# A change to a kernel

A Trainium2 kernel in Tile for eight cores. Each change is traced through the code before it is run; then its result is given, and at the end why.

## The inputs

From the reference program:

~~~python
D_MODEL = 1024
BATCH = 1
SEQ = 1024
DEPTH = 1
N_MIXERS = 2
CHUNK = 64
NORM_EPS = 1e-6
ML_HEADS = 4
ML_QK_DIM = D_MODEL // (2 * ML_HEADS)
ML_V_DIM = D_MODEL // ML_HEADS
ML_QK_WIDTH = ML_HEADS * ML_QK_DIM
ML_V_WIDTH = ML_HEADS * ML_V_DIM
ML_PROJ = 2 * ML_QK_WIDTH + 2 * ML_V_WIDTH + 2 * ML_HEADS
ML_GATE_CAP = 15.0
GDN_K_HEADS = 8
GDN_V_HEADS = 16
GDN_HEAD_DIM = 128
GDN_KEY_WIDTH = GDN_K_HEADS * GDN_HEAD_DIM
GDN_VAL_WIDTH = GDN_V_HEADS * GDN_HEAD_DIM
GDN_CONV_DIM = 2 * GDN_KEY_WIDTH + GDN_VAL_WIDTH
GDN_CONV_WIDTH = 4
GDN_PROJ = GDN_CONV_DIM + GDN_VAL_WIDTH + 2 * GDN_V_HEADS
D_FF = ((8 * D_MODEL + 3 * 256 - 1) // (3 * 256)) * 256
N_ML_LAYERS = (DEPTH + N_MIXERS - 1) // N_MIXERS
N_GDN_LAYERS = DEPTH // N_MIXERS
kernel_name = 'hybrid_mlstm_gdn_adaln_block'
_drawn_inputs = setup_float32
def setup_float32(seed: int = 0) -> dict:
    key = jax.random.key(0)
    ks = jax.random.split(key, 20)
    f32 = jnp.float32
    def nrm(k, shape, scale):
        return jax.random.normal(k, shape, f32) * scale
    x = nrm(ks[0], (BATCH, SEQ, D_MODEL), 1.0)
    c = nrm(ks[1], (BATCH, D_MODEL), 1.0)
    ada_w = nrm(ks[2], (DEPTH, D_MODEL, 6 * D_MODEL), 0.5 * D_MODEL ** -0.5)
    ada_b = nrm(ks[3], (DEPTH, 6 * D_MODEL), 0.02)
    ml_w_in = nrm(ks[4], (N_ML_LAYERS, D_MODEL, ML_PROJ), D_MODEL ** -0.5)
    i_bias = nrm(ks[5], (N_ML_LAYERS, ML_HEADS), 0.1)
    f_bias = jnp.linspace(3.0, 6.0, ML_HEADS, dtype=f32)[None, :] + nrm(ks[6], (N_ML_LAYERS, ML_HEADS), 0.1)
    ml_b_if = jnp.concatenate([i_bias, f_bias], axis=-1)
    ml_norm_w = 1.0 + nrm(ks[7], (N_ML_LAYERS, ML_V_WIDTH), 0.02)
    ml_w_out = nrm(ks[8], (N_ML_LAYERS, ML_V_WIDTH, D_MODEL), ML_V_WIDTH ** -0.5)
    gdn_w_in = nrm(ks[9], (N_GDN_LAYERS, D_MODEL, GDN_PROJ), D_MODEL ** -0.5)
    gdn_conv_w = nrm(ks[10], (N_GDN_LAYERS, GDN_CONV_WIDTH, GDN_CONV_DIM), GDN_CONV_WIDTH ** -0.5)
    gdn_a_log = jnp.log(jax.random.uniform(ks[11], (N_GDN_LAYERS, GDN_V_HEADS), f32, 1.0, 16.0))
    dt = jnp.exp(jax.random.uniform(ks[12], (N_GDN_LAYERS, GDN_V_HEADS), f32,
                                    math.log(1e-3), math.log(1e-1)))
    gdn_dt_bias = dt + jnp.log(-jnp.expm1(-dt))
    gdn_norm_w = 1.0 + nrm(ks[13], (N_GDN_LAYERS, GDN_HEAD_DIM), 0.02)
    gdn_w_out = nrm(ks[14], (N_GDN_LAYERS, GDN_VAL_WIDTH, D_MODEL), GDN_VAL_WIDTH ** -0.5)
    ffn_w_gate_up = nrm(ks[15], (DEPTH, D_MODEL, 2 * D_FF), D_MODEL ** -0.5)
    ffn_w_down = nrm(ks[16], (DEPTH, D_FF, D_MODEL), D_FF ** -0.5)
    final_norm_w = 1.0 + nrm(ks[17], (D_MODEL,), 0.02)
    return {'x': x, 'c': c, 'ada_w': ada_w, 'ada_b': ada_b,
            'ml_w_in': ml_w_in, 'ml_b_if': ml_b_if, 'ml_norm_w': ml_norm_w, 'ml_w_out': ml_w_out,
            'gdn_w_in': gdn_w_in, 'gdn_conv_w': gdn_conv_w, 'gdn_a_log': gdn_a_log,
            'gdn_dt_bias': gdn_dt_bias, 'gdn_norm_w': gdn_norm_w, 'gdn_w_out': gdn_w_out,
            'ffn_w_gate_up': ffn_w_gate_up, 'ffn_w_down': ffn_w_down, 'final_norm_w': final_norm_w}
def setup_float32(seed=0):
    import zlib
    import numpy as np
    out = dict(_drawn_inputs(seed))
    spreads = {}
    factors = {}
    for name, (base, spread) in spreads.items():
        noise = np.random.default_rng([zlib.crc32(name.encode()), seed]).standard_normal(out[name].shape)
        drawn = base * np.exp(spread * noise) if base else spread * noise
        out[name] = jnp.asarray(drawn.astype(out[name].dtype))
    for name, factor in factors.items():
        out[name] = (out[name] * factor).astype(out[name].dtype)
    return out
def setup_inputs():
    return {k: jnp.asarray(v).astype(jnp.bfloat16) for k, v in setup_float32(0).items()}
~~~

## The kernel

This version passes the check below.

~~~python
import concourse.bass as bass
import concourse.tile as tile
from concourse import mybir
from concourse.libnrt import PhysicalAddress, get_dma_mask_from_physical, logical_to_physical_core_id
from concourse.masks import make_identity, make_upper_triangular
from concourse.kernels.custom_comms.mesh import tile_mesh_allgather_device, tile_mesh_alltoall_device
from concourse.kernels.custom_comms.operand import DstId, remote_transfer
AF = mybir.ActivationFunctionType
OP = mybir.AluOpType
F32 = mybir.dt.float32
BF = mybir.dt.bfloat16
AX = mybir.AxisListType
ALL = ("core_a", "core_b", "hbm")
GROUPS = [list(range(8))]
P = 128
KT = 8
EPS = 1e-6
FF = 2816
FH = FF // 2
NJ = FH // P
OC = ((0, 320), (320, 640), (640, 896), (896, 1024))
EARLY = ("ada", "wqk", "mine", "wv", "wo", "M", "cmg", "mi", "qT", "kT", "Ed", "v_sb", "zeros", "xn", "wg", "kw", "F", "qs")
def input_shard_spec():
    return {
        "ada_w": (None, ALL, None),
        "c": (None, ALL),
        "x": (None, ALL, None),
    }
def route(arm, rank):
    lg = arm.logical % 128
    src = arm.pa.phys
    dst = logical_to_physical_core_id(lg - lg % 8 + rank, arm.node_id_4 & 1, trn_type="TRN2")
    pa = PhysicalAddress.from_phys(dst)
    mask = get_dma_mask_from_physical(src, dst)
    return DstId(rid=pa.rid, pnc=pa.pnc), mask
def after(tc, ins, other, sync=True):
    cls = mybir.DependencyClass.Sync if sync else mybir.DependencyClass.NoSync
    tc.add_manual_dep(ins.ins, other.ins.name, mybir.DependencyInfo(cls, mybir.DependencyReason.DATA),
                      reason="order")
class Ordered:
    def __init__(self, tc, eng):
        self.tc, self.eng, self.ordered, self.last = tc, eng, False, None
    def _run(self, ins):
        if self.ordered and self.last is not None:
            after(self.tc, ins, self.last, sync=False)
        self.last = ins
        return ins
    def __getattr__(self, name):
        fn = getattr(self.eng, name)
        return lambda *a, **k: self._run(fn(*a, **k))
class Scalar(Ordered):
    def __init__(self, tc):
        super().__init__(tc, tc.nc.scalar)
        self.load, self.since = None, []
    def table(self, name):
        load = self.eng.preload_act_table_set(name)
        for one in self.since:
            after(self.tc, load, one, sync=False)
        if self.load is not None:
            after(self.tc, load, self.load, sync=False)
        self.load, self.since = load, []
    def _run(self, ins):
        after(self.tc, ins, self.load, sync=False)
        self.since.append(ins)
        return super()._run(ins)
class Loads:
    def __init__(self, tc):
        self.tc, self.last = tc, None
    def __call__(self, out, in_, hold=None):
        ins = self.tc.nc.sync.dma_start(out, in_)
        if self.last is not None:
            after(self.tc, ins, self.last, sync=False)
        if hold is not None:
            after(self.tc, ins, hold)
        self.last = ins
        return ins
def kernel(tc, ins, outs):
    nc = tc.nc
    out = outs[0]
    x = ins["x"][0]
    act = Scalar(tc)
    ve = Ordered(tc, nc.vector)
    pe = Ordered(tc, nc.tensor)
    load = Loads(tc)
    w_in = ins["ml_w_in"][0].rearrange("(k p) n -> p k n", p=P)
    with tc.tile_pool(name="const", bufs=1) as const, \
         tc.tile_pool(name="work", bufs=2) as work, \
         tc.psum_pool(name="psa", bufs=4) as psa, \
         tc.psum_pool(name="psw", bufs=4) as psw:
        early_cm = tc.tile_pool(name="early", bufs=1)
        early = early_cm.__enter__()
        def T_(shape, dt, name, pool=None):
            return (pool or (early if name in EARLY or name[:2] in ("pt", "hT", "E_") else const)).tile(
                shape, dt, name=name)
        ccol = T_([P, 1], BF, "ccol")
        nc.scalar.dma_start(ccol[:], ins["c"].rearrange("o p -> p o"))
        xown = T_([P, 1024], BF, "xown")
        load(xown[:], x)
        ada = T_([P, 6144], BF, "ada")
        load(ada[:, 0:2048], ins["ada_w"][0][:, 0:2048])
        wo = T_([P, KT, 1024], BF, "wo")
        pid = nc.sync.partition_id()
        hd = pid // 2
        fh = (pid % 2) * FH
        adab = T_([56, P], BF, "adab")
        load(adab[0:48, :], ins["ada_b"][0].rearrange("(c p) -> c p", p=P))
        load(adab[48:56, :], ins["ml_norm_w"][0].rearrange("(c p) -> c p", p=P))
        wg = T_([P, KT, 8], BF, "wg")
        load(wg[:], w_in[:, :, 3072:3080])
        bif = T_([P, 8], BF, "bif")
        load(bif[:], ins["ml_b_if"][:].partition_broadcast(P))
        wqk = T_([P, KT, P], BF, "wqk")
        wv = T_([P, KT, P], BF, "wv")
        load(wqk[:], w_in[:, :, bass.ds(hd * 128 + (pid % 2) * 512, 128)])
        idb = T_([P, P], BF, "idb")
        make_identity(nc, idb[:])
        act.table("natural_log_exp_and_others")
        epsc = T_([P, 1], F32, "epsc")
        ve.memset(epsc[:], EPS)
        def rsqrt(o, i, bias=0.0):
            act.activation(o, i, AF.Ln, bias=bias)
            act.activation(o, o, AF.Exp, scale=-0.5)
        mhalf = T_([P, 4], F32, "mhalf")
        nc.gpsimd.memset(mhalf[:], -0.5)
        def pool_rsqrt(o):
            nc.gpsimd.tensor_tensor(o, o, mhalf[:, 0:o.free_size()], OP.pow)
        cc_ = T_([P, 1], F32, "cc_")
        ve.tensor_scalar(cc_[:], ccol[:], -1.0, 80.0, OP.mult, OP.min)
        ce = T_([P, 1], F32, "ce")
        act.activation(ce[:], cc_[:], AF.Exp)
        ve.tensor_scalar(ce[:], ce[:], 1.0, None, OP.add)
        ve.reciprocal(ce[:], ce[:])
        cact = T_([P, 1], BF, "cact")
        ve.tensor_tensor(cact[:], ccol[:], ce[:], OP.mult)
        ve.ordered = pe.ordered = True
        bps = psa.tile([P, 56], BF, name="bps", tag="a")
        pe.transpose(bps[:], adab[:], idb[:56, :56])
        b8 = T_([P, 48], F32, "b8")
        ve.tensor_scalar(b8[:], bps[:, 0:48], 0.125, None, OP.mult)
        for lo in (8, 32):
            ve.tensor_scalar(b8[:, lo:lo + 8], b8[:, lo:lo + 8], 0.125, None, OP.add)
        nwh = T_([P, 8], F32, "nwh")
        ve.tensor_scalar(nwh[:], bps[:, 48:56], 0.5, None, OP.mult)
        sq = work.tile([P, 1024], BF, name="sq")
        r1 = T_([P, 1], F32, "r1")
        act.activation(sq[:], xown[:], AF.Square, scale=1.0 / 32.0, accum_out=r1[:])
        rsqrt(r1[:], r1[:], epsc[:])
        xn = T_([P, 1024], BF, "xn")
        ve.tensor_scalar(xn[:], xown[:], r1[:], None, OP.mult)
        def mod_part(lo, hi):
            n = hi - lo
            mps = psa.tile([P, n], F32, name=f"mps{lo}", tag="a")
            for q in range(n):
                pe.matmul(mps[:, q:q + 1], ada[:, (lo + q) * P:(lo + q + 1) * P], cact[:],
                                 start=True, stop=True)
            mp = T_([P, n], F32, f"mp{lo}")
            return mp, ve.tensor_tensor(mp[:], mps[:], b8[:, lo:hi], OP.add)
        def mod_sum(mall, lo, hi):
            ms = T_([P, hi - lo], F32, f"ms{lo}")
            ve.tensor_reduce(ms[:], mall[:].rearrange("p r f -> p f r"), AX.X, OP.add)
            return ms
        mp1, mp1_done = mod_part(0, 16)
        mall1 = T_([P, 8, 16], F32, "mall1")
        tile_mesh_allgather_device(tc, mall1[:], mp1[:], "R p f -> S p R f", replica_groups=GROUPS)
        load(wv[:], w_in[:, :, bass.ds(pid * 128 + 1024, 128)], mp1_done)
        def warm(n, src):
            junk = psa.tile([P, 256], F32, name="junk", tag="a")
            for _ in range(n):
                pe.matmul(junk[:, 0:src.free_size()], idb[:], src, start=True, stop=True)
        warm(3, xown[:, 0:256])
        tps = [psa.tile([P, 4, P], BF, name=f"tp{c}", tag="a") for c in range(2)]
        for q in range(KT):
            k = (0, 2, 1, 3)[q // 2] * 2 + q % 2
            pe.transpose(tps[k // 2 % 2][:, k // 4 * 2 + k % 2, :], xn[:, k * P:(k + 1) * P], idb[:])
        warm(8, xn[:, 0:256])
        ms1 = mod_sum(mall1, 0, 16)
        sh1 = ms1[:, 0:8]
        sc1 = ms1[:, 8:16]
        hc = [T_([P, 2, P], BF, f"hc{c}") for c in range(4)]
        hT = [T_([P, 8, 2, P], BF, f"hT{c}") for c in range(4)]
        for c in range(4):
            for k2 in range(2):
                k = 2 * c + k2
                if c % 2 == 0:
                    ve.tensor_scalar(hc[c][:, k2, :], tps[0][:, c + k2, :], sc1[:, k:k + 1], sh1[:, k:k + 1],
                                            OP.mult, OP.add)
                else:
                    act.activation(hc[c][:, k2, :], tps[1][:, c - 1 + k2, :], AF.Identity, bias=sh1[:, k:k + 1],
                                   scale=sc1[:, k:k + 1])
        triu = T_([P, P], F32, "triu")
        make_upper_triangular(nc, triu[:])
        onesf = T_([P, P], F32, "onesf")
        ve.memset(onesf[:], 1.0)
        mg = T_([P, 8, 3], F32, "mg")
        ga = T_([P, 8, 3], F32, "ga")
        with tc.collective(replica_groups=GROUPS, shared_outs=[t[:] for t in hT] + [ga[:]], sems=5,
                           stream="pieces") as cc:
            def piece(c):
                inc = cc.remote_dma_broadcast_einops(hT[c][:].rearrange("p r k t -> p r (k t)"),
                                                     hc[c][:].rearrange("p k t -> p (k t)"),
                                                     remote_sem=cc.sems[c], repeat="R p f -> S p R f")
                cc.wait_inc(cc.sems[c], inc, acquire=[hT[c][:]])
            for c in range(3):
                piece(c)
            mp_ = [psw.tile([P, 512], F32, name="mp_", tag="w") for _ in range(2)]
            def project(ks):
                for k in ks:
                    for hf in range(2):
                        pe.matmul(mp_[hf][:], wqk[:, k, :], hT[k // 2][:, 4 * hf:4 * hf + 4, k % 2, :],
                                  start=(k == 0), stop=(k == KT - 1))
            gp = psa.tile([P, 8], F32, name="gp", tag="a")
            for k in range(KT):
                pe.matmul(gp[:], hc[k // 2][:, k % 2, :], wg[:, k, :], start=(k == 0), stop=(k == KT - 1))
            warm(10, xn[:, 0:256])
            z = T_([P, 8], F32, "z")
            ve.tensor_tensor(z[:], gp[:], bif[:], OP.add)
            ve.tensor_scalar(z[:], z[:], 2.0 / 15.0, 80.0, OP.mult, OP.min)
            act.activation(z[:], z[:], AF.Exp)
            ve.tensor_scalar(z[:], z[:], 1.0, None, OP.add)
            ve.reciprocal(z[:], z[:])
            ve.tensor_scalar(z[:], z[:], -30.0, 15.0, OP.mult, OP.add)
            L = T_([P, 4], F32, "L")
            act.activation(L[:], z[:, 4:8], AF.Exp, scale=-1.0)
            act.activation(L[:], L[:], AF.Ln, bias=1.0)
            lp = psa.tile([P, 2, 4], F32, name="lp", tag="a")
            pe.matmul(lp[:, 0, :], triu[:], L[:], start=True, stop=True)
            pe.matmul(lp[:, 1, :], onesf[:], L[:], start=True, stop=True)
            mgv = mg[:].rearrange("p (h i) c -> p h i c", i=2)
            ve.tensor_tensor(mgv[:, :, :, 0], z[:, 0:4].unsqueeze(2).to_broadcast([P, 4, 2]),
                             lp[:, 0, :].unsqueeze(2).to_broadcast([P, 4, 2]), OP.add)
            for q in range(2):
                mg_done = ve.tensor_copy(mgv[:, :, :, q + 1], lp[:, q, :].unsqueeze(2).to_broadcast([P, 4, 2]))
            load(wo[:, 0:2, :], w_in[:, 0:2, 2048:3072], mg_done)
            load(ada[:, 2048:4096], ins["ada_w"][0][:, 2048:4096])
            ig = cc.remote_dma_broadcast_einops(ga[:], mg[:], remote_sem=cc.sems[4], rearrange="R p S t -> S p R t")
            cc.wait_inc(cc.sems[4], ig, acquire=[ga[:]])
            piece(3)
            sent = nc.cur_bb.bb.instructions
            last_piece = [i for i in sent if "RemoteDMABroadcast" in type(i).__name__][-1]
        act.ordered = True
        zeros = T_([P, 512], F32, "zeros")
        nc.gpsimd.memset(zeros[:], 0.0)
        off = T_([P, 9], F32, "off")
        ve.memset(off[:, 0:1], 0.0)
        ve.tensor_tensor_scan(off[:, 1:9], zeros[:, 0:8], ga[:, :, 2], 0.0, OP.add, OP.add)
        gcol = T_([P, 8], F32, "gcol")
        gcol_done = ve.tensor_tensor(gcol[:], ga[:, :, 0], off[:, 0:8], OP.add)
        em = T_([P, 8], F32, "em")
        ve.tensor_tensor(em[:], ga[:, :, 1], off[:, 0:8], OP.add)
        cmask = T_([P, P], F32, "cmask")
        nc.gpsimd.memset(cmask[:], 0.0)
        nc.gpsimd.affine_select(out=cmask[:], in_=cmask[:], compare_op=OP.is_ge, fill=1e30,
                                base=0, pattern=[[1, P]], channel_multiplier=-1)
        idf = T_([P, P], F32, "idf")
        make_identity(nc, idf[:])
        cmg = T_([P, 8, P], F32, "cmg")
        for hf in range(2):
            nc.gpsimd.tensor_tensor(cmg[:, 4 * hf:4 * hf + 4, :], cmask[:].unsqueeze(1).to_broadcast([P, 4, P]),
                                    gcol[:, 4 * hf:4 * hf + 4].unsqueeze(2).to_broadcast([P, 4, P]), OP.subtract)
        M = T_([P, 1024], F32, "M")
        mi = T_([P, 8, P], F32, "mi")
        wsc = T_([P, 4], F32, "wsc")
        m511 = M[:, 511:512]
        def gate_rows(hf):
            gr = psa.tile([P, 512], F32, name="gr", tag="a")
            for b in range(4):
                pe.matmul(gr[:, b * P:(b + 1) * P], gcol[:, 4 * hf + b:4 * hf + b + 1].to_broadcast([P, P]), idf[:],
                          start=True, stop=True)
            ve.tensor_tensor_scan(M[:, hf * 512:(hf + 1) * 512], zeros[:], gr[:], m511 if hf else 0.0, OP.max, OP.max)
        def masked(hf):
            hs = slice(4 * hf, 4 * hf + 4)
            Mh = M[:, hf * 512:(hf + 1) * 512].rearrange("p (a b) -> p a b", a=4)
            ve.tensor_tensor(cmg[:, hs, :], cmg[:, hs, :], Mh, OP.add)
        project(range(0, 6))
        gate_rows(0)
        project(range(6, KT))
        mine = T_([P, 1024], BF, "mine")
        qT = T_([P, 1024], BF, "qT")
        kT = T_([P, 1024], BF, "kT")
        act.activation(mine[:, 0:512], mp_[0][:], AF.Copy, scale=128.0 ** -0.25)
        mine_done = ve.tensor_scalar(mine[:, 512:1024], mp_[1][:], 128.0 ** -0.25, None, OP.mult)
        masked(0)
        ve.tensor_scalar(wsc[:], gcol[:, 0:4], m511, None, OP.subtract)
        gate_rows(1)
        masked(1)
        def behind(cc):
            tc.add_manual_dep(cc.barrier_signals[0], last_piece.name,
                              mybir.DependencyInfo(mybir.DependencyClass.NoSync, mybir.DependencyReason.DATA),
                              reason="order")
        with tc.collective(replica_groups=GROUPS, shared_outs=[qT[:], kT[:]], sems=4,
                           alternate_barrier_sems=True) as cc:
            behind(cc)
            for arm in tc.SwitchCoreId([mybir.EngineType.Pool], n=128):
                rank = arm.logical % 8
                own, mask0 = route(arm, rank)
                mate, mask1 = route(arm, rank ^ 1)
                assert mask0 == mask1 == 0xFFFF
                for hf in range(2):
                    sl = slice(hf * 512, (hf + 1) * 512)
                    dst = (qT, kT)[rank % 2][:, sl]
                    cc.remote_dma_fused([remote_transfer(
                        dst_ids=[own, mate], dma_engine_mask=0xFFFF, remote_sem=cc.sems[2 * (rank % 2) + hf].sem,
                        src=mine[:, sl], dsts=[dst, dst])])
            for hf in range(2):
                for q, t in enumerate((qT, kT)):
                    cc.wait_inc(cc.sems[2 * q + hf], 16, acquire=[t[:, hf * 512:(hf + 1) * 512]])
        for hf in range(2):
            hs = slice(4 * hf, 4 * hf + 4)
            Mh = M[:, hf * 512:(hf + 1) * 512].rearrange("p (a b) -> p a b", a=4)
            nc.gpsimd.tensor_tensor(mi[:, hs, :], Mh, idf[:].unsqueeze(1).to_broadcast([P, 4, P]), OP.mult)
        wout = T_([P, KT, 1024], BF, "wout")
        fnw = T_([P, 1024], BF, "fnw")
        wgu = T_([P, KT, 2, FH], BF, "wgu")
        wosrc = ins["ml_w_out"][0].rearrange("(k p) n -> p k n", p=P)
        gsrc = ins["ffn_w_gate_up"][0].rearrange("(k p) (g n) -> p k g n", p=P, g=2)
        dsrc = ins["ffn_w_down"][0]
        load(ada[:, 4096:6144], ins["ada_w"][0][:, 4096:6144], mine_done)
        for q in range(1, 4):
            load(wo[:, 2 * q:2 * q + 2, :], w_in[:, 2 * q:2 * q + 2, 2048:3072])
        bulk = []
        for lo, hi in OC:
            bulk.append((wout[:, :, lo:hi], wosrc[:, :, lo:hi]))
        for j0, w in ((0, 3 * P), (3 * P, 4 * P), (7 * P, 4 * P)):
            for k in range(KT):
                bulk.append((wgu[:, k, :, j0:j0 + w], gsrc[:, k, :, bass.ds(fh + j0, w)]))
        bulk.insert(20, (fnw[:], ins["final_norm_w"][:].partition_broadcast(P)))
        def load_bulk(n, hold=None):
            for q in range(n):
                load(*bulk.pop(0), hold if q == 0 else None)
        v_sb = T_([P, 8, 129], BF, "v_sb")
        nc.gpsimd.memset(v_sb[:, :, 128:129], 1.0)
        def vproj(b4):
            ps = psa.tile([P, 4, P], F32, name="vps", tag="a")
            for i in range(4):
                for k in range(KT):
                    pe.matmul(ps[:, i, :], hT[k // 2][:, 4 * b4 + i, k % 2, :], wv[:, k, :],
                              start=(k == 0), stop=(k == KT - 1))
            act.copy(v_sb[:, 4 * b4:4 * b4 + 4, 0:128], ps[:])
        Es = {}
        def decay(hf, i):
            j, w = 4 * hf + i, (3 - i) * P
            Es[j] = T_([P, w], BF, f"E_{j}")
            act.activation(Es[j][:], M[:, (j + 1) * P:(j + 1) * P + w], AF.Exp, bias=gcol[:, j:j + 1], scale=-1.0)
        def diagonal(hf):
            act.activation(Ed[:, 4 * hf:4 * hf + 4, :], cmg[:, 4 * hf:4 * hf + 4, :], AF.Exp, scale=-1.0)
        Ed = T_([P, 8, P], BF, "Ed")
        F = T_([P, 512], BF, "F")
        qs = T_([P, 512], BF, "qs")
        for i in range(3):
            decay(0, i)
        diagonal(0)
        y = T_([P, 8, 130], BF, "y")
        yss = y[:].rearrange("p a b -> p (a b)").bitcast(F32).rearrange("p (a b) -> p a b", a=8)
        pts = {}
        def scores(hf):
            for i in range(4):
                j, w = 4 * hf + i, (4 - i) * P
                sps = psw.tile([P, 512], F32, name="sps", tag="w")
                pe.matmul(sps[:, 0:w], kT[:, j * P:(j + 1) * P], qT[:, j * P:j * P + w], start=True, stop=True)
                pt = pts[j] = T_([P, w], BF, f"pt{j}")
                ve.tensor_tensor(pt[:, 0:P], sps[:, 0:P], Ed[:, j, :], OP.mult)
                if i < 3:
                    ve.tensor_tensor(pt[:, P:w], sps[:, P:w], Es[j][:], OP.mult)
        dda = T_([P, 8], F32, "dda")
        def values(tts):
            n = len(tts)
            nd = psa.tile([P, n, 256], F32, name="nd", tag="a")
            hs = slice(tts[0], tts[0] + n)
            for ti, tt in enumerate(tts):
                j0 = tt // 4 * 4
                if j0:
                    pe.matmul(nd[:, ti, 0:129], qs[:, (tt - 4) * P:(tt - 3) * P], cst[:], start=True, stop=False)
                for j in range(j0, tt + 1):
                    pe.matmul(nd[:, ti, 0:129], pts[j][:, (tt - j) * P:(tt - j + 1) * P], v_sb[:, j, :],
                              start=(j == 0), stop=(j == tt))
            for ti, tt in enumerate(tts):
                sqh = work.tile([P, P], BF, name="sqh")
                act.activation(sqh[:], nd[:, ti, 0:128], AF.Square, scale=1.0 / 16.0, accum_out=yss[:, tt, 64:65])
            ve.tensor_copy(y[:, hs, 0:128], nd[:, :, 0:128])
            ve.tensor_copy(dda[:, hs], nd[:, :, 128])
        def tail():
            dd = T_([P, 8], F32, "dd")
            ve.scalar_tensor_tensor(dd[:], dda[:], -1.0, em[:], OP.mult, OP.max)
            ve.tensor_tensor(dd[:], dd[:], dda[:], OP.max)
            ve.scalar_tensor_tensor(dd[:], dd[:], 0.5 * EPS, dd[:], OP.mult, OP.mult)
            return ve.tensor_tensor(yss[:, :, 64], yss[:, :, 64], dd[:], OP.add)
        so1 = T_([P, 1024], BF, "so1")
        def ogate(nh):
            ps = psw.tile([P, 512], F32, name="ops", tag="w")
            for k in range(KT):
                pe.matmul(ps[:], hc[k // 2][:, k % 2, :], wo[:, k, nh * 512:(nh + 1) * 512],
                          start=(k == 0), stop=(k == KT - 1))
            act.activation(so1[:, nh * 512:(nh + 1) * 512], ps[:], AF.Tanh, scale=0.5)
        def gate_add(nh):
            ve.tensor_scalar(so1[:, nh * 512:(nh + 1) * 512], so1[:, nh * 512:(nh + 1) * 512], 1.0, None, OP.add)
        vproj(0)
        scores(0)
        act.activation(wsc[:], wsc[:], AF.Exp)
        for i in range(3):
            decay(1, i)
        diagonal(1)
        act.activation(F[:], M[:, 512:1024], AF.Exp, bias=m511, scale=-1.0)
        ktp = psa.tile([P, 4, P], BF, name="ktp", tag="a")
        for j in range(4):
            pe.transpose(ktp[:, j, :], kT[:, j * P:(j + 1) * P], idb[:])
        kw = T_([P, 4, P], BF, "kw")
        ve.tensor_tensor(kw[:], ktp[:], wsc[:].unsqueeze(2).to_broadcast([P, 4, P]), OP.mult)
        vproj(1)
        for w in (64, 32, 16, 8, 4, 2, 1):
            nc.gpsimd.tensor_tensor(mi[:, :, 0:w], mi[:, :, 0:w], mi[:, :, w:2 * w], OP.add)
        nc.gpsimd.tensor_tensor(em[:], em[:], mi[:, :, 0], OP.subtract)
        scores(1)
        ve.tensor_tensor(qs[:], qT[:, 512:1024], F[:], OP.mult)
        cps = psw.tile([P, 129], F32, name="cps", tag="w")
        for j in range(4):
            pe.matmul(cps[:], kw[:, j, :], v_sb[:, j, :], start=(j == 0), stop=(j == 3))
        cst = T_([P, 129], BF, "cst")
        act.copy(cst[:], cps[:])
        values((0, 1))
        values((2, 3))
        mp2, _ = mod_part(16, 48)
        act.activation(em[:], em[:], AF.Exp)
        values((4, 5))
        values((6, 7))
        act.table("silu_and_others")
        tail()
        load_bulk(1)
        yr = T_([P, 8, 130], BF, "yr")
        yrf = yr[:].rearrange("p a b -> p (a b)").bitcast(F32)
        mall2 = T_([P, 8, 32], F32, "mall2")
        with tc.collective(replica_groups=GROUPS, shared_outs=[yr[:], mall2[:]], sems=2,
                           stream="heads") as cc:
            behind(cc)
            yv = yrf.rearrange("p (a b) -> p a b", a=8)
            i0 = cc.remote_dma_broadcast_einops(yv, yss, remote_sem=cc.sems[0], rearrange="R p S t -> S p R t")
            i1 = cc.remote_dma_broadcast_einops(mall2[:], mp2[:], remote_sem=cc.sems[1], repeat="R p f -> S p R f")
            cc.wait_inc(cc.sems[0], i0, acquire=[yr[:]])
            cc.wait_inc(cc.sems[1], i1, acquire=[mall2[:]])
        ogate(0)
        ogate(1)
        grow = [T_([P, 1024], BF, "g1row"), T_([P, 1024], BF, "g2row")]
        def gate_row(t, col, nm):
            gb = T_([P, 8], BF, nm + "b")
            ve.tensor_copy(gb[:], col)
            for hf in range(2):
                ps = psa.tile([P, 512], F32, name="gps", tag="a")
                for k in range(4):
                    pe.matmul(ps[:, k * P:(k + 1) * P], gb[:, 4 * hf + k:4 * hf + k + 1].to_broadcast([P, P]),
                              idb[:], start=True, stop=True)
                act.copy(t[:, hf * 512:(hf + 1) * 512], ps[:])
        warm(14, qT[:, 0:256])
        early_cm.__exit__(None, None, None)
        late_cm = tc.tile_pool(name="late", bufs=1)
        late = late_cm.__enter__()
        wd = T_([P, NJ, 1024], BF, "wd", late)
        for j in range(NJ):
            bulk.append((wd[:, j, :], dsrc[bass.ds(fh + j * P, P), :]))
        rs = T_([P, 4], F32, "rs")
        ssv = yrf.rearrange("p (h i b) -> p h i b", h=4, i=2)
        rs_add = ve.tensor_tensor(rs[:], ssv[:, :, 0, 64], ssv[:, :, 1, 64], OP.add)
        load_bulk(15, rs_add)
        pool_rsqrt(rs[:])
        yn = T_([P, 8, P], BF, "yn")
        def gated(h):
            hs = slice(4 * h, 4 * h + 4)
            gate_add(h)
            ve.tensor_tensor(yn[:, hs, :], yr[:, hs, 0:128],
                             so1[:, h * 512:(h + 1) * 512].rearrange("p (i n) -> p i n", i=4), OP.mult)
        gated(0)
        ms2 = mod_sum(mall2, 16, 48)
        gate_row(grow[0], ms2[:, 0:8], "g1")
        drs = T_([P, 4, P], BF, "drs")
        ve.tensor_tensor(drs[:], idb[:].unsqueeze(1).to_broadcast([P, 4, P]),
                         rs[:].unsqueeze(2).to_broadcast([P, 4, P]), OP.mult)
        gated(1)
        sh2 = ms2[:, 8:16]
        sc2 = ms2[:, 16:24]
        parts = ((0, 3), (3, 5), (5, 8))
        ytp = [psa.tile([P, hi - lo, P], F32, name="ytp", tag="a") for lo, hi in parts]
        ynT = [T_([P, hi - lo, P], BF, f"ynT{lo}") for lo, hi in parts]
        where = {k: (q, k - lo) for q, (lo, hi) in enumerate(parts) for k in range(lo, hi)}
        for k in range(KT):
            q, i = where[k]
            pe.matmul(ytp[q][:, i, :], yn[:, k, :], drs[:, k // 2, :], start=True, stop=True)
        for q, (lo, hi) in enumerate(parts):
            if q == 1:
                for k in range(lo, hi):
                    act.activation(ynT[q][:, k - lo, :], ytp[q][:, k - lo, :], AF.Copy, scale=nwh[:, k:k + 1])
            else:
                ve.tensor_tensor(ynT[q][:], ytp[q][:], nwh[:, lo:hi].unsqueeze(2).to_broadcast([P, hi - lo, P]),
                                 OP.mult)
        x1 = T_([P, 1024], F32, "x1")
        xb = T_([P, 1024], BF, "xb")
        s2 = T_([P, 5], F32, "s2")
        ve.memset(s2[:, 4:5], EPS)
        for nq, (lo, hi) in enumerate(OC):
            sl = slice(lo, hi)
            ops = psw.tile([P, hi - lo], F32, name="ops", tag="w")
            for k in range(KT):
                q, i = where[k]
                pe.matmul(ops[:], ynT[q][:, i, :], wout[:, k, sl], start=(k == 0), stop=(k == KT - 1))
            ve.tensor_tensor(x1[:, sl], ops[:], grow[0][:, sl], OP.mult)
            ve.tensor_tensor(x1[:, sl], x1[:, sl], xown[:, sl], OP.add)
            sq = work.tile([P, 320], BF, name="sq2")
            act.activation(sq[:, 0:hi - lo], x1[:, sl], AF.Square, scale=1.0 / 32.0, accum_out=s2[:, nq:nq + 1])
            if nq == 3:
                ve.tensor_copy(xb[:, sl], x1[:, sl])
            else:
                nc.gpsimd.tensor_copy(xb[:, sl], x1[:, sl])
        g2b = T_([P, 8], BF, "g2b")
        ve.tensor_copy(g2b[:], ms2[:, 24:32])
        g2ps = [psw.tile([P, 512], F32, name="g2ps", tag="w") for _ in range(2)]
        for k in range(8):
            pe.matmul(g2ps[k // 4][:, k % 4 * P:(k % 4 + 1) * P], g2b[:, k:k + 1].to_broadcast([P, P]),
                      idb[:], start=True, stop=True)
        warm(3, grow[0][:, 0:256])
        ve.ordered = act.ordered = pe.ordered = False
        r2 = T_([P, 1], F32, "r2")
        ve.tensor_reduce(r2[:], s2[:], AX.X, OP.add)
        pool_rsqrt(r2[:])
        dr2 = T_([P, P], BF, "dr2")
        ve.tensor_scalar(dr2[:], idb[:], r2[:], None, OP.mult)
        h2T = [T_([P, 2, 4, P], BF, f"h2T{c}") for c in range(2)]
        tps = [psa.tile([P, 4, P], F32, name=f"tq{c}", tag="a") for c in range(2)]
        for q in range(KT):
            k = q // 2 + q % 2 * 4
            pe.matmul(tps[k // 4][:, k % 4, :], xb[:, k * P:(k + 1) * P], dr2[:], start=True, stop=True)
        for k in range(KT):
            o = h2T[k // 4][:, 0, k % 4, :]
            if k < 4:
                ev = ve.tensor_scalar(o, tps[0][:, k, :], sc2[:, k:k + 1], sh2[:, k:k + 1], OP.mult, OP.add)
            else:
                act.activation(o, tps[1][:, k - 4, :], AF.Identity, bias=sh2[:, k:k + 1], scale=sc2[:, k:k + 1])
        def to_partner(moves):
            with tc.collective(replica_groups=GROUPS, shared_outs=[d for d, _ in moves], sems=len(moves),
                               alternate_barrier_sems=True) as cc:
                for arm in tc.SwitchCoreId([mybir.EngineType.Pool], n=128):
                    to, mask = route(arm, arm.logical % 8 ^ 1)
                    assert mask == 0xFFFF
                    for q, (dst, src) in enumerate(moves):
                        cc.remote_dma_fused([remote_transfer(dst_ids=[to], dma_engine_mask=mask,
                                                             remote_sem=cc.sems[q].sem, src=src, dst=dst)])
                for q, (dst, _) in enumerate(moves):
                    cc.wait_inc(cc.sems[q], 16, acquire=[dst])
        load_bulk(13, ev)
        to_partner([(h2T[c][:, 1, :, :], h2T[c][:, 0, :, :]) for c in range(2)])
        actT = T_([P, NJ, 256], BF, "actT", late)
        pgs = {}
        def gate_up(j, part):
            cs = slice(part.start * P, part.stop * P)
            for g in range(2):
                for k in range(KT):
                    pe.matmul(pgs[j][:, g, cs], wgu[:, k, g, j * P:(j + 1) * P], h2T[k // 4][:, part, k % 4, :],
                                     start=(k == 0), stop=(k == KT - 1))
        def product(j):
            sg_ = work.tile([P, 256], F32, name="sg_")
            act.activation(sg_[:], pgs[j][:, 0, :], AF.Silu)
            return ve.tensor_tensor(actT[:, j, :], sg_[:], pgs[j][:, 1, :], OP.mult)
        for part in (slice(0, 1), slice(1, 2)):
            for j in range(3):
                if part.start == 0:
                    pgs[j] = psa.tile([P, 2, 256], F32, name="pg", tag="a")
                gate_up(j, part)
        for j in range(3):
            prod = product(j)
        load_bulk(NJ, prod)
        og = T_([P, 7, 2, 512], BF, "og", late)
        after(tc, nc.gpsimd.memset(og[:], 0.0), prod)
        for hf in range(2):
            act.copy(grow[1][:, hf * 512:(hf + 1) * 512], g2ps[hf][:])
        for j in range(3, NJ):
            pgs[j] = psa.tile([P, 2, 256], F32, name="pg", tag="a")
            gate_up(j, slice(0, 2))
            product(j)
        act.table("natural_log_exp_and_others")
        part = T_([P, 2, 512], BF, "part", late)
        rpart = T_([P, 2, 512], BF, "rpart", late)
        for j in range(NJ):
            ve.tensor_tensor(wd[:, j, :], wd[:, j, :], grow[1][:], OP.mult)
        def down(dp, tok, sl, stop):
            for j in range(NJ):
                pe.matmul(dp, actT[:, j, tok * P:(tok + 1) * P], wd[:, j, sl], start=(j == 0),
                                 stop=stop and j == NJ - 1)
        halves = [slice(0, 512), slice(512, 1024)]
        pd = [psa.tile([P, 512], F32, name="pd", tag="a") for _ in halves]
        for nh, sl in enumerate(halves):
            down(pd[nh][:], 1, sl, True)
            if nh == 0:
                ve.tensor_copy(part[:, 0, :], pd[nh][:])
            else:
                act.copy(part[:, 1, :], pd[nh][:])
        to_partner([(rpart[:, nh, :], part[:, nh, :]) for nh in range(2)])
        xr = T_([P, 2, 512], BF, "xr", late)
        for nh in range(2):
            ve.tensor_tensor(xr[:, nh, :], x1[:, halves[nh]], rpart[:, nh, :], OP.add)
        s3 = T_([P, 3], F32, "s3")
        zf = T_([P, 1024], F32, "zf", late)
        chunks = ((0, 512), (512, 768), (768, 1024))
        dqs = [psa.tile([P, hi - lo], F32, name="dq", tag="a") for lo, hi in chunks]
        def finish(q):
            lo, hi = chunks[q]
            pe.matmul(dqs[q][:], idb[:], xr[:].rearrange("p h n -> p (h n)")[:, lo:hi], start=False, stop=True)
            sq = work.tile([P, 512], BF, name="sq3")
            act.activation(sq[:, 0:hi - lo], dqs[q][:], AF.Square, scale=1.0 / 32.0, accum_out=s3[:, q:q + 1])
            ve.tensor_tensor(zf[:, lo:hi], dqs[q][:], fnw[:, lo:hi], OP.mult)
        down(dqs[0][:], 0, slice(*chunks[0]), False)
        down(dqs[1][:], 0, slice(*chunks[1]), False)
        finish(0)
        finish(1)
        down(dqs[2][:], 0, slice(*chunks[2]), False)
        finish(2)
        r3 = T_([P, 1], F32, "r3")
        ve.tensor_reduce(r3[:], s3[:], AX.X, OP.add)
        rsqrt(r3[:], r3[:], epsc[:])
        of = T_([P, 2, 512], BF, "of", late)
        ve.tensor_scalar(of[:, 0, :], zf[:, 0:512], r3[:], None, OP.mult)
        act.activation(of[:, 1, :], zf[:, 512:1024], AF.Copy, scale=r3[:])
        with tc.collective(replica_groups=GROUPS, shared_outs=[og[:]], sems=14, alternate_barrier_sems=True) as cc:
            for arm in tc.SwitchCoreId([mybir.EngineType.Pool], n=256):
                rank = arm.logical % 8
                if rank:
                    to, mask = route(arm, 0)
                    assert bin(mask).count("1") == (16 if rank < 4 else 8)
                    for h in range(2):
                        cc.remote_dma_fused([remote_transfer(dst_ids=[to], dma_engine_mask=mask,
                                                             remote_sem=cc.sems[7 * h + rank - 1].sem,
                                                             src=of[:, h, :], dst=og[:, rank - 1, h, :])])
                else:
                    cc.wait_entry_barrier(synchronizes=[og[:]])
                    for q in range(14):
                        r, h = q % 7, q // 7
                        cc.wait_inc(cc.sems[q], 16 if r < 3 else 8, acquire=[og[:, r, h, :]])
        for h in range(2):
            for r in range(8):
                src = og[:, r - 1, h, :] if r else of[:, h, :]
                (nc.sync if r % 2 == 0 else nc.scalar).dma_start(out[0, r * P:(r + 1) * P, h * 512:(h + 1) * 512], src)
        late_cm.__exit__(None, None, None)
~~~

## The check

Each version is built for the chip and then run in the instruction-level simulator with its race detector on. The run must end, and the outputs must be finite and agree with the reference within bounds. A version can fail by a data race, a semaphore race, a deadlock, NaN or inf, wrong values, a read of memory that it has not written, or a refusal by the build. The simulator fills memory that was never written with NaN and refuses most reads of bytes that still belong to an earlier tile. Tile gives a tile its slot at its first write; tiles of one tag take their slots in the order in which the code first writes them, while other ready work may be reordered; a deadlock over slots is found when the kernel is built. The race detector takes semaphore waits and drains, with what follows from them, as order. Queue order serves between TensorE's matmuls and transposes, except in the row-tile case below; on another engine it does not order a compute instruction's write after an earlier compute instruction's read, whatever the distance. It also counts as data races, when nothing orders them, two engines on one PSUM bank and 32-partition quadrant, reads included; two matmuls from different row tiles of one tiling mode into one bank and quadrant; and two Pool instructions in which different Q7 cores both read or both write the same 16 partitions, the cores being counted from each operand's start partition. A wait on an engine's compute instruction covers its earlier compute instructions. Most reads of SBUF or PSUM bytes last written under another tensor's name are refused, padding included.

## Change 1, to the kernel above

~~~diff
--- before.py
+++ after.py
@@ -309,7 +309,7 @@
             Mh = M[:, hf * 512:(hf + 1) * 512].rearrange("p (a b) -> p a b", a=4)
             nc.gpsimd.tensor_tensor(mi[:, hs, :], Mh, idf[:].unsqueeze(1).to_broadcast([P, 4, P]), OP.mult)
         wout = T_([P, KT, 1024], BF, "wout")
-        fnw = T_([P, 1024], BF, "fnw")
+        fnw = T_([P, 512], BF, "fnw")
         wgu = T_([P, KT, 2, FH], BF, "wgu")
         wosrc = ins["ml_w_out"][0].rearrange("(k p) n -> p k n", p=P)
         gsrc = ins["ffn_w_gate_up"][0].rearrange("(k p) (g n) -> p k g n", p=P, g=2)
@@ -323,7 +323,7 @@
         for j0, w in ((0, 3 * P), (3 * P, 4 * P), (7 * P, 4 * P)):
             for k in range(KT):
                 bulk.append((wgu[:, k, :, j0:j0 + w], gsrc[:, k, :, bass.ds(fh + j0, w)]))
-        bulk.insert(20, (fnw[:], ins["final_norm_w"][:].partition_broadcast(P)))
+        bulk.insert(20, (fnw[:], ins["final_norm_w"][bass.ds(pid % 2 * 512, 512)].partition_broadcast(P)))
         def load_bulk(n, hold=None):
             for q in range(n):
                 load(*bulk.pop(0), hold if q == 0 else None)
@@ -438,7 +438,9 @@
             cc.wait_inc(cc.sems[1], i1, acquire=[mall2[:]])
         ogate(0)
         ogate(1)
-        grow = [T_([P, 1024], BF, "g1row"), T_([P, 1024], BF, "g2row")]
+        grow = [T_([P, 1024], BF, "g1row")]
+        grow2 = T_([P, 512], BF, "g2row")
+        odd = nc.vector.partition_id() % 2
         def gate_row(t, col, nm):
             gb = T_([P, 8], BF, nm + "b")
             ve.tensor_copy(gb[:], col)
@@ -452,9 +454,13 @@
         early_cm.__exit__(None, None, None)
         late_cm = tc.tile_pool(name="late", bufs=1)
         late = late_cm.__enter__()
-        wd = T_([P, NJ, 1024], BF, "wd", late)
-        for j in range(NJ):
-            bulk.append((wd[:, j, :], dsrc[bass.ds(fh + j * P, P), :]))
+        wd = T_([P, 2 * NJ, 512], BF, "wd", late)
+        dv = dsrc.rearrange("(w j p) n -> w p j n", w=2, p=P)
+        for w in range(2):
+            sel = pid % 2 if w == 0 else 1 - pid % 2
+            for j0, j1 in ((0, 3), (3, 6), (6, 9), (9, 11)):
+                bulk.append((wd[:, w * NJ + j0:w * NJ + j1, :],
+                             dv[bass.ds(sel, 1), :, j0:j1, bass.ds(pid % 2 * 512, 512)].rearrange("w p j n -> p (w j) n")))
         rs = T_([P, 4], F32, "rs")
         ssv = yrf.rearrange("p (h i b) -> p h i b", h=4, i=2)
         rs_add = ve.tensor_tensor(rs[:], ssv[:, :, 0, 64], ssv[:, :, 1, 64], OP.add)
@@ -507,12 +513,11 @@
                 ve.tensor_copy(xb[:, sl], x1[:, sl])
             else:
                 nc.gpsimd.tensor_copy(xb[:, sl], x1[:, sl])
-        g2b = T_([P, 8], BF, "g2b")
-        ve.tensor_copy(g2b[:], ms2[:, 24:32])
-        g2ps = [psw.tile([P, 512], F32, name="g2ps", tag="w") for _ in range(2)]
-        for k in range(8):
-            pe.matmul(g2ps[k // 4][:, k % 4 * P:(k % 4 + 1) * P], g2b[:, k:k + 1].to_broadcast([P, P]),
-                      idb[:], start=True, stop=True)
+        g2b = T_([P, 4], BF, "g2b")
+        ve.tensor_copy(g2b[:], ms2[:, bass.ds(odd * 4 + 24, 4)])
+        g2ps = psw.tile([P, 512], F32, name="g2ps", tag="w")
+        for k in range(4):
+            pe.matmul(g2ps[:, k * P:(k + 1) * P], g2b[:, k:k + 1].to_broadcast([P, P]), idb[:], start=True, stop=True)
         warm(3, grow[0][:, 0:256])
         ve.ordered = act.ordered = pe.ordered = False
         r2 = T_([P, 1], F32, "r2")
@@ -531,20 +536,31 @@
                 ev = ve.tensor_scalar(o, tps[0][:, k, :], sc2[:, k:k + 1], sh2[:, k:k + 1], OP.mult, OP.add)
             else:
                 act.activation(o, tps[1][:, k - 4, :], AF.Identity, bias=sh2[:, k:k + 1], scale=sc2[:, k:k + 1])
-        def to_partner(moves):
-            with tc.collective(replica_groups=GROUPS, shared_outs=[d for d, _ in moves], sems=len(moves),
-                               alternate_barrier_sems=True) as cc:
-                for arm in tc.SwitchCoreId([mybir.EngineType.Pool], n=128):
-                    to, mask = route(arm, arm.logical % 8 ^ 1)
-                    assert mask == 0xFFFF
-                    for q, (dst, src) in enumerate(moves):
-                        cc.remote_dma_fused([remote_transfer(dst_ids=[to], dma_engine_mask=mask,
-                                                             remote_sem=cc.sems[q].sem, src=src, dst=dst)])
-                for q, (dst, _) in enumerate(moves):
-                    cc.wait_inc(cc.sems[q], 16, acquire=[dst])
+        OWN, PARTNER = 0, 1
+        xs = T_([P, 2, 512], BF, "xs", late)
+        halves = [slice(0, 512), slice(512, 1024)]
+        def send(cc, to, mask, sem, dst, src):
+            cc.remote_dma_fused([remote_transfer(dst_ids=[to], dma_engine_mask=mask, remote_sem=sem.sem,
+                                                 src=src, dst=dst)])
         load_bulk(13, ev)
-        to_partner([(h2T[c][:, 1, :, :], h2T[c][:, 0, :, :]) for c in range(2)])
-        actT = T_([P, NJ, 256], BF, "actT", late)
+        with tc.collective(replica_groups=GROUPS, shared_outs=[t[:, PARTNER, :, :] for t in h2T] + [xs[:]], sems=4,
+                           alternate_barrier_sems=True) as cc:
+            for arm in tc.SwitchCoreId([mybir.EngineType.Pool], n=128):
+                r = arm.logical % 8
+                to, mask = route(arm, r ^ 1)
+                me, _ = route(arm, r)
+                assert mask == 0xFFFF
+                for c in range(2):
+                    send(cc, to, mask, cc.sems[c], h2T[c][:, PARTNER, :, :], h2T[c][:, OWN, :, :])
+                send(cc, to, mask, cc.sems[2], xs[:, r % 2, :], xb[:, halves[1 - r % 2]])
+                send(cc, me, mask, cc.sems[3], xs[:, r % 2, :], xb[:, halves[r % 2]])
+            for c in range(2):
+                cc.wait_inc(cc.sems[c], 16, acquire=[h2T[c][:, PARTNER, :, :]])
+            for c in range(2, 4):
+                cc.wait_inc(cc.sems[c], 16, acquire=[xs[:]])
+        runs = ((0, 4), (4, 8), (8, 10), (10, 11))
+        run_of = {j: (q, j - lo) for q, (lo, hi) in enumerate(runs) for j in range(lo, hi)}
+        actT = [[T_([P, hi - lo, 2, P], BF, f"actT{w}{lo}", late) for lo, hi in runs] for w in range(2)]
         pgs = {}
         def gate_up(j, part):
             cs = slice(part.start * P, part.stop * P)
@@ -555,7 +571,13 @@
         def product(j):
             sg_ = work.tile([P, 256], F32, name="sg_")
             act.activation(sg_[:], pgs[j][:, 0, :], AF.Silu)
-            return ve.tensor_tensor(actT[:, j, :], sg_[:], pgs[j][:, 1, :], OP.mult)
+            q, i = run_of[j]
+            for w in range(2):
+                ws = slice(w * P, (w + 1) * P)
+                slot = odd if w == OWN else 1 - odd
+                done = ve.tensor_tensor(actT[0][q][:, i, bass.ds(slot, 1), :], sg_[:, ws].unsqueeze(1),
+                                        pgs[j][:, 1, ws].unsqueeze(1), OP.mult)
+            return done
         for part in (slice(0, 1), slice(1, 2)):
             for j in range(3):
                 if part.start == 0:
@@ -563,75 +585,84 @@
                 gate_up(j, part)
         for j in range(3):
             prod = product(j)
-        load_bulk(NJ, prod)
-        og = T_([P, 7, 2, 512], BF, "og", late)
-        after(tc, nc.gpsimd.memset(og[:], 0.0), prod)
-        for hf in range(2):
-            act.copy(grow[1][:, hf * 512:(hf + 1) * 512], g2ps[hf][:])
+        load_bulk(len(bulk), prod)
+        SL = 518
+        og = [T_([P, 8, SL], BF, f"og{t}", late) for t in range(2)]
+        ogf = [t[:].rearrange("p a b -> p (a b)").bitcast(F32).rearrange("p (a b) -> p a b", a=8) for t in og]
+        for t in range(2):
+            after(tc, nc.gpsimd.memset(og[t][:], 0.0), prod)
+            nc.gpsimd.memset(ogf[t][:, 0, 258:259], 0.5 * EPS)
+        act.copy(grow2[:], g2ps[:])
         for j in range(3, NJ):
             pgs[j] = psa.tile([P, 2, 256], F32, name="pg", tag="a")
             gate_up(j, slice(0, 2))
             product(j)
         act.table("natural_log_exp_and_others")
-        part = T_([P, 2, 512], BF, "part", late)
-        rpart = T_([P, 2, 512], BF, "rpart", late)
-        for j in range(NJ):
-            ve.tensor_tensor(wd[:, j, :], wd[:, j, :], grow[1][:], OP.mult)
-        def down(dp, tok, sl, stop):
+        for j in range(2 * NJ):
+            ve.tensor_tensor(wd[:, j, :], wd[:, j, :], grow2[:], OP.mult)
+        with tc.collective(replica_groups=GROUPS, shared_outs=[t[:] for t in actT[1]], sems=len(runs),
+                           alternate_barrier_sems=True) as cc:
+            for arm in tc.SwitchCoreId([mybir.EngineType.Pool], n=128):
+                to, mask = route(arm, arm.logical % 8 ^ 1)
+                for q in range(len(runs)):
+                    send(cc, to, mask, cc.sems[q], actT[1][q][:], actT[0][q][:])
+            for q in range(len(runs)):
+                cc.wait_inc(cc.sems[q], 16, acquire=[actT[1][q][:]])
+        cut = ((0, 320), (320, 512))
+        pd = [[psw.tile([P, 512], F32, name="pd", tag="w")]]
+        pd.append([psw.tile([P, hi - lo], F32, name="pd", tag="w") for lo, hi in cut])
+        spans = [((0, 512),), cut]
+        def down(t, c, w):
+            lo, hi = spans[t][c]
+            o = pd[t][c][:]
+            if w == 0:
+                pe.matmul(o, idb[:], xs[:, t, lo:hi], start=True, stop=False)
             for j in range(NJ):
-                pe.matmul(dp, actT[:, j, tok * P:(tok + 1) * P], wd[:, j, sl], start=(j == 0),
-                                 stop=stop and j == NJ - 1)
-        halves = [slice(0, 512), slice(512, 1024)]
-        pd = [psa.tile([P, 512], F32, name="pd", tag="a") for _ in halves]
-        for nh, sl in enumerate(halves):
-            down(pd[nh][:], 1, sl, True)
-            if nh == 0:
-                ve.tensor_copy(part[:, 0, :], pd[nh][:])
-            else:
-                act.copy(part[:, 1, :], pd[nh][:])
-        to_partner([(rpart[:, nh, :], part[:, nh, :]) for nh in range(2)])
-        xr = T_([P, 2, 512], BF, "xr", late)
-        for nh in range(2):
-            ve.tensor_tensor(xr[:, nh, :], x1[:, halves[nh]], rpart[:, nh, :], OP.add)
-        s3 = T_([P, 3], F32, "s3")
-        zf = T_([P, 1024], F32, "zf", late)
-        chunks = ((0, 512), (512, 768), (768, 1024))
-        dqs = [psa.tile([P, hi - lo], F32, name="dq", tag="a") for lo, hi in chunks]
-        def finish(q):
-            lo, hi = chunks[q]
-            pe.matmul(dqs[q][:], idb[:], xr[:].rearrange("p h n -> p (h n)")[:, lo:hi], start=False, stop=True)
+                q, i = run_of[j]
+                pe.matmul(o, actT[w][q][:, i, t, :], wd[:, w * NJ + j, lo:hi], start=False,
+                          stop=w == 1 and j == NJ - 1)
+        def rows(t, c):
+            lo, hi = spans[t][c]
             sq = work.tile([P, 512], BF, name="sq3")
-            act.activation(sq[:, 0:hi - lo], dqs[q][:], AF.Square, scale=1.0 / 32.0, accum_out=s3[:, q:q + 1])
-            ve.tensor_tensor(zf[:, lo:hi], dqs[q][:], fnw[:, lo:hi], OP.mult)
-        down(dqs[0][:], 0, slice(*chunks[0]), False)
-        down(dqs[1][:], 0, slice(*chunks[1]), False)
-        finish(0)
-        finish(1)
-        down(dqs[2][:], 0, slice(*chunks[2]), False)
-        finish(2)
-        r3 = T_([P, 1], F32, "r3")
-        ve.tensor_reduce(r3[:], s3[:], AX.X, OP.add)
-        rsqrt(r3[:], r3[:], epsc[:])
-        of = T_([P, 2, 512], BF, "of", late)
-        ve.tensor_scalar(of[:, 0, :], zf[:, 0:512], r3[:], None, OP.mult)
-        act.activation(of[:, 1, :], zf[:, 512:1024], AF.Copy, scale=r3[:])
-        with tc.collective(replica_groups=GROUPS, shared_outs=[og[:]], sems=14, alternate_barrier_sems=True) as cc:
-            for arm in tc.SwitchCoreId([mybir.EngineType.Pool], n=256):
-                rank = arm.logical % 8
-                if rank:
-                    to, mask = route(arm, 0)
-                    assert bin(mask).count("1") == (16 if rank < 4 else 8)
-                    for h in range(2):
-                        cc.remote_dma_fused([remote_transfer(dst_ids=[to], dma_engine_mask=mask,
-                                                             remote_sem=cc.sems[7 * h + rank - 1].sem,
-                                                             src=of[:, h, :], dst=og[:, rank - 1, h, :])])
-                else:
-                    cc.wait_entry_barrier(synchronizes=[og[:]])
-                    for q in range(14):
-                        r, h = q % 7, q // 7
-                        cc.wait_inc(cc.sems[q], 16 if r < 3 else 8, acquire=[og[:, r, h, :]])
-        for h in range(2):
-            for r in range(8):
-                src = og[:, r - 1, h, :] if r else of[:, h, :]
-                (nc.sync if r % 2 == 0 else nc.scalar).dma_start(out[0, r * P:(r + 1) * P, h * 512:(h + 1) * 512], src)
+            act.activation(sq[:, 0:hi - lo], pd[t][c][:], AF.Square, scale=1.0 / 32.0,
+                           accum_out=ogf[t][:, 0, 256 + c:257 + c])
+            ve.tensor_tensor(og[t][:, 0, lo:hi], pd[t][c][:], fnw[:, lo:hi], OP.mult)
+        def gather(t):
+            with tc.collective(replica_groups=GROUPS, shared_outs=[og[t][:, 1:8, :]], sems=7, stream=f"rows{t}",
+                               alternate_barrier_sems=True) as cc:
+                for arm in tc.SwitchCoreId([mybir.EngineType.Pool], n=256):
+                    rank = arm.logical % 8
+                    if rank:
+                        to, mask = route(arm, 0)
+                        assert bin(mask).count("1") == (16 if rank < 4 else 8)
+                        send(cc, to, mask, cc.sems[rank - 1], og[t][:, rank, :], og[t][:, 0, :])
+                    else:
+                        cc.wait_entry_barrier(synchronizes=[og[t][:, 1:8, :]])
+                        for r in range(1, 8):
+                            cc.wait_inc(cc.sems[r - 1], 16 if r < 4 else 8, acquire=[og[t][:, r, :]])
+        def store(t):
+            r3 = T_([P, 4], F32, f"r3{t}")
+            for g2 in range(2):
+                gs = slice(2 * g2, 2 * g2 + 2)
+                ve.tensor_reduce(r3[:, gs], ogf[t][:, 4 * g2:4 * g2 + 4, 256:259].rearrange("p (g r) c -> p g r c", r=2),
+                                 AX.XY, OP.add)
+                pool_rsqrt(r3[:, gs])
+                for g in range(2 * g2, 2 * g2 + 2):
+                    v = og[t][:, 2 * g:2 * g + 2, 0:512]
+                    ve.tensor_scalar(v, v, r3[:, g:g + 1], None, OP.mult)
+                    (nc.sync if g % 2 == 0 else nc.scalar).dma_start(
+                        out[0, (2 * g + t) * P:(2 * g + t + 1) * P, :].rearrange("p (r n) -> p r n", r=2), v)
+        down(0, 0, 0)
+        down(1, 0, 0)
+        down(0, 0, 1)
+        rows(0, 0)
+        gather(0)
+        down(1, 0, 1)
+        rows(1, 0)
+        store(0)
+        down(1, 1, 0)
+        down(1, 1, 1)
+        rows(1, 1)
+        gather(1)
+        store(1)
         late_cm.__exit__(None, None, None)
~~~

### Trace

1. Hunks in order.
 - `fnw` becomes [P,512]; its load takes columns from `pid % 2 * 512`.
 - `g2row` becomes `grow2` [P,512]; `odd` is VectorE's own parity value.
 - `wd` becomes [P,22,512]: own FF half, then the partner's, one column half; eight loads.
 - `g2ps` becomes one bank, with `g2b` read at `odd*4+24`.
 - `to_partner` goes; one collective with 4 semaphores moves `h2T` and `xs`.
 - `actT` becomes two sets of four tiles; `product` writes a slot chosen by `odd`.
 - `og` becomes two [P,8,518] tiles with a float32 view `ogf`, zeroed, plus an epsilon word.
 - The down projection uses three `psw` banks; a 4-semaphore `actT` exchange precedes it.
 - `rows`, `gather` and `store` replace the old finish: the norm is applied after the gather.

2. Loads. The bulk list holds 4+24+1 = 29 entries, then 8 for `wd`, total 37. The calls take 1, 15, 13, then `len(bulk)` = 8. `fnw` is at index 20, inside the first 29. The runs (0,3),(3,6),(6,9),(9,11) cover j = 0..10 for both w. `wd` row `w*NJ+j` holds FF rows of half `pid%2` for w=0 and of the other half for w=1, with columns `pid%2*512`. All of `wd` is written before use.

3. Residual exchange. Core r has token tile r%2 of its pair. It sends `xb[:, halves[1 - r%2]]` to the partner's `xs[:, r%2]` and `xb[:, halves[r%2]]` to its own. On core 0, slot 0 comes from itself and slot 1 from core 1's `halves[0]`. Both are core 0's column half. Could one semaphore be met by the other sender? Partner writes raise `sems[2]` and self writes `sems[3]`, 16 each, and both waits acquire `xs`. Every byte of `xs` is acquired before the identity matmul.

4. `product`. For w=OWN the slot is `odd`, otherwise `1 - odd`. On an even core own tokens fill slot 0 and partner tokens slot 1; on an odd core it is reversed. The slot is therefore the token tile of the pair. Both operands are [P,1,128], one in PSUM and one in SBUF, which VectorE may take. The two writes together fill slots 0 and 1.

5. `actT` exchange. Runs (0,4),(4,8),(8,10),(10,11) send `actT[0][q]` into the partner's `actT[1][q]` under `sems[q]`, each with a wait of 16. In `down`, w=1 pairs the partner's activations with `wd` rows 11..21, which are the partner's FF half. The sum over w=0 and w=1 is the full FF contraction for one column half.

6. PSUM. `pd` takes banks of tag "w": [P,512], [P,320], [P,192]. First writes run `down(0,0,0)`, `down(1,0,0)`, `down(1,1,0)`. Earlier holders are `ops` (last read by VectorE) and `g2ps` (read by `act.copy(grow2)`), all read before. Four slots suffice for three. Do interleaved groups clear each other's bits? By the Trainium skill's page "PSUM — Partial Sum Buffer", `first_mm` clears its own bank, and each group has its own bank. Only the identity matmul has `start=True`. That closes it.

7. Space. New: `og` 16576 instead of 14336 bytes, `actT` 11264 instead of 5632, `xs` 2048. Removed: `part`, `rpart`, `xr`, `of` at 2048 each and `zf` at 4096, with 1024 each saved on `fnw` and `g2row`. The total falls.

8. Gather on core 0. Slot r gets core r's slot 0: 512 bf16 values, then float32 words 256, 257, 258. Tile 0 writes word 256, leaving 257 zero from the memset; tile 1 writes 256 and 257. Word 258 is 0.5*EPS in each sent slot, so a pair sums to mean square plus EPS. Core 0 obtains the right scale and stores rows `(2*g+t)*P`, both halves. Semaphores wait 16 for r<4 and 8 above, matching the mask assertion. Core 0's values look right.

9. `store` is not inside the arm for rank 0. Every core runs it, just as every core ran the old output DMAs. What do ranks 1..7 hold in `og[t][:, 1:8]`? Nothing is sent to them, since `route(arm, 0)` sends only to rank 0. These slots hold what `nc.gpsimd.memset(og[t][:], 0.0)` left. Only one slot gets an epsilon:
 `nc.gpsimd.memset(ogf[t][:, 0, 258:259], 0.5 * EPS)`.

10. Run `store(0)` on rank 3. Group g=0 sums slots 0 and 1: own mean square plus 0.5*EPS, positive. Group g=1 sums slots 2 and 3: words 256..258 are all 0, sum 0. Groups 2 and 3 are likewise 0.

11. `pool_rsqrt(r3[:, gs])` then raises with `OP.pow` and exponent -0.5. For 0.0 that is an infinity. Does a bias or clamp stand between? `pool_rsqrt` takes only `o`; there is none, and `tensor_reduce` adds none.

12. Next `ve.tensor_scalar(v, v, r3[:, g:g + 1], None, OP.mult)` multiplies the zeros of slots 2 and 3 by infinity, which gives NaN. The DMA after it stores NaN into `out` rows of tile 2g+t on that core. In the old code these cores stored plain zeros and never normalised them; their `r3` came from their own rows plus `epsc`. The infinity arises on seven cores, on every schedule.

13. Remaining places. In-place scaling of slot 0 follows the send that reads it; both name `og[t]`, so the read is a tracked access. Two memsets of `og[t]` run on Pool from partition 0, so the same Q7 core serves each partition. The combination of `stream` and `alternate_barrier_sems` has its handling outside the printed lines.

14. Weighing. Indices, counts, banks and semaphores close on the rank 0 path. The certain fault is pow(0, -0.5) on ranks 1..7, then 0 times infinity in `v` and in `out` there. The open point is whether only rank 0's output is examined; the check also forbids non-finite values, so the forecast is NaN or inf.

Verdict before the run: it produces NaN or inf (chance of passing: 35 in 100).

### Result

The version produced NaN or inf.

~~~text
concourse.bass_interp.WorkerFailure: Worker process crashed during simulation: 2 (exit code 1), 3 (exit code 1), 4 (exit code 1), 6 (exit code 1), 7 (exit code 1)
Worker 2 raised bass_rust.NonfiniteError: r30_3000 has 128 nonfinite elements, 100%
(The other workers' errors are in this exception's `raised`, and on stderr.)
~~~

## Trying a fix

Steps 9 to 12 found it. `r30_3000` is tile `r30` of `store(0)`; 128 elements, 100%, is one `r3[:, g:g + 1]` column, on worker 2 likely `g` = 1. A repair needs a positive sum for every group: epsilon in all eight slots of both tiles.

~~~diff
--- before.py
+++ after.py
@@ -592,5 +592,5 @@
         for t in range(2):
             after(tc, nc.gpsimd.memset(og[t][:], 0.0), prod)
-            nc.gpsimd.memset(ogf[t][:, 0, 258:259], 0.5 * EPS)
+            nc.gpsimd.memset(ogf[t][:, :, 258:259], 0.5 * EPS)
         act.copy(grow2[:], g2ps[:])
         for j in range(3, NJ):
~~~

With 0.5 * EPS in each slot, an untouched pair sums to EPS, its root factor is 1000, and zero rows stay zero. Core 0 is unchanged, since each arriving slot of 518 elements overwrites word 258 with the same value. The memset follows the full-tile memset on the same partitions and precedes the entry barrier, so no new order or space is needed. The remaining risk is a race or tolerance miss hidden by the early stop, judged modest. Chance of passing: 82 in 100.

The patched version produced NaN or inf.

~~~text
concourse.bass_interp.WorkerFailure: Worker process crashed during simulation: 8 (exit code 1)
Worker 8 raised bass_rust.NonfiniteError: og0_1743 has 1 nan elements, 0.0015082046332046332%
~~~

### A second try, on top of the first

The run shows the first fault gone: `r30` is not named, and a fault that the early stop could hide now appears. The percentage is one element in 66304, which is 128 * 518, one whole bf16 slot of `og0`. Only the send in `gather(0)` reads that shape, `og[t][:, 0, :]`. Columns 512 to 517 of it hold the float32 words 256 to 258. `accum_out` writes a sum of squares to word 256; its low 16 bits are arbitrary mantissa bits, and read as bf16 they can spell a NaN though the float32 is finite. Change 1 packed such words into the sent slot. The send has to name the slot as float32. A float32 word over two bf16 values takes its exponent from the upper, finite one. The `heads` collective already sends `yss` to `yv` this way. `gather` serves both tiles, so one line mends both.

~~~diff
--- before.py
+++ after.py
@@ -636,5 +636,5 @@
                         to, mask = route(arm, 0)
                         assert bin(mask).count("1") == (16 if rank < 4 else 8)
-                        send(cc, to, mask, cc.sems[rank - 1], og[t][:, rank, :], og[t][:, 0, :])
+                        send(cc, to, mask, cc.sems[rank - 1], ogf[t][:, rank, :], ogf[t][:, 0, :])
                     else:
                         cc.wait_entry_barrier(synchronizes=[og[t][:, 1:8, :]])
~~~

Both views cover the same 1036 bytes per partition, so counts, addresses, semaphores and waits keep their values, and only the element type of the transfer changes. Every word is then finite: packed bf16 pairs, sums, zero or epsilon. `store` reads columns 0 to 511 as bf16 and the rest through `ogf`. The risk left is a race or a tolerance miss that the stop hid, and the handling of the rearranged bitcast view in `remote_transfer`; both seem small. Chance of passing: 84 in 100.

The patched version passed the check.

The run confirms both lines together; the patched version was not run on a chip. The epsilon line cures the infinity: empty pairs now sum to EPS. The float32 view sends the same 1036 bytes per partition to the same places, so it only lets the check read them by their true type; the program does as before there. Neither line adds order or gives up part of the change, and no printed place calls for more mending.

## Why change 1 failed

Two rules decide the case, both shown by the messages: the simulator refuses a nonfinite value that a VectorE instruction or a `remote_dma_fused` send reads, as here, on any worker, even one whose rows are not needed, and it judges values in the element type of the access.

What protected these lines before was that each core normalised only its own rows, with `epsc` as bias, and that `of` and the old `og` held nothing but bf16 values. The `heads` collective, which carries float32 sums beside bf16 values, already named them through `yss` and `yv`.

For the second fault, a bf16 value is NaN when its exponent bits are all ones and its mantissa is not zero. The low half of a finite float32 can look like that, while a float32 laid over two finite bf16 values stays finite.

On a chip only the checker objects: ranks 1 to 7 would fill their own unneeded rows of groups 1 to 3 with NaN, while rank 0's slots all arrive with epsilon, and a transfer without a cast moves the same bytes under either view (not run).

The trace in hindsight. The forecast was right. Steps 9 to 11 decided it. The sums recount: 4+24+1 = 29 bulk entries, 37 with `wd`, and 16576 bytes for `og`. The NaN in `out` of step 12 was not reached on worker 2, which stopped at the scale. Step 14's doubt is settled: intermediate values on cores that deliver no needed output are examined too. The seven cores of step 12 follow from the code; the first message lists five workers and prints the error of worker 2 alone. The second message names a worker 8, so the workers are likely not numbered from 0 as the ranks are. Step 13 rested partly on left-out lines about `stream` and `alternate_barrier_sems`; the patched version passed with both. The trace named no second fault, though one was there: step 8 counted the float32 words in the slot and did not ask in which type the send reads them.

To carry over. When a normalisation moves after a gather to one core but still runs on all, work it out on the cores that receive nothing: their zero-filled slots need a positive term, here the epsilon, before any negative power, or those cores must skip it. Where float32 words ride in a bf16 tile, send it through a float32 view, so that the simulator does not judge half a word as a bf16 value; the bytes sent are the same.
